# A change to a kernel

A Trainium2 kernel in Tile. Each change is traced through the code before it is run; then its result is given, and at the end why.

## The inputs

From the reference program:

~~~python
D_MODEL = 1024
BATCH = 1
SEQ = 512
DEPTH = 1
EPS = 1e-6
D_MIX = D_MODEL
HG_HEADS = 4
HG_DK = 128
HG_DV = 128
HG_WIDTH = HG_HEADS * HG_DV
HG_CHUNK = 64
NSA_HEADS = 8
NSA_KV_GROUPS = 2
NSA_HD = 64
NSA_WIDTH = NSA_HEADS * NSA_HD
NSA_KV = NSA_KV_GROUPS * NSA_HD
CMP_BLOCK = 32
CMP_STRIDE = 16
CMP_HIDDEN = 256
SEL_BLOCK = 64
N_SEL = 16
WINDOW = 512
Q_BLOCK = 128
ROPE_THETA = 10000.0
N_EXPERTS = 64
TOP_K = 8
N_GROUPS = 8
TOPK_GROUPS = 4
EXPERT_HIDDEN = 256
SHARED_HIDDEN = 256
ROUTED_SCALE = 2.5
EXPERT_BLOCK = 128
IN_SPLITS = (HG_WIDTH,) * 4 + (NSA_WIDTH,) + (NSA_KV,) * 6 + (3 * NSA_HEADS,)
IN_COLS = 4 * HG_WIDTH + NSA_WIDTH + 6 * NSA_KV + 3 * NSA_HEADS
DEPTH_2 = 2
HEAD_DIM = 64
N_Q_HEADS = 8
N_KV_HEADS = 2
ATTN_WIDTH = N_Q_HEADS * HEAD_DIM
KV_WIDTH = N_KV_HEADS * HEAD_DIM
LRU_HEADS = 4
LRU_WIDTH = LRU_HEADS * HEAD_DIM
CONV_GROUPS = 4
CONV_WIDTH = CONV_GROUPS * HEAD_DIM
MIX_WIDTH = ATTN_WIDTH + LRU_WIDTH + CONV_WIDTH
WINDOW_2 = 128
def setup_inputs(seed=0):
    out = dict(first_inputs(seed))
    for name, value in second_inputs(seed + 1).items():
        if name != "x":
            out[name + "_2"] = value
    return out
def setup_inputs(seed=0):
    import zlib
    import numpy as np
    out = dict(_drawn_inputs(seed))
    spreads = {}
    factors = {'norm1_g': 2.745,
     'hg_norm_g': 5.719,
     'cmp_pos_k': 8.0,
     'cmp_b1_k': 44.363,
     'cmp_b1_v': 43.662,
     'attn_sinks_2': 3.595,
     'lru_gate_a_b_2': 25.472,
     'lru_gate_x_b_2': 8.0,
     'g_final_2': 8.108,
     'cmp_pos_v': 6.705,
     'norm2_g': 3.924}
    for name, (base, spread) in spreads.items():
        noise = np.random.default_rng([zlib.crc32(name.encode()), seed]).standard_normal(out[name].shape)
        drawn = base * np.exp(spread * noise) if base else spread * noise
        out[name] = __import__('jax').numpy.asarray(drawn.astype(out[name].dtype))
    for name, factor in factors.items():
        out[name] = (out[name] * factor).astype(out[name].dtype)
    return out
~~~

## The kernel

This version passes the check below. Parts that the changes do not touch are left out, as marked.

~~~python
from contextlib import nullcontext
import numpy as np
import concourse.bass as bass
import concourse.tile as tile
from concourse import mybir
F32 = mybir.dt.float32
F32R = mybir.dt.float32r
BF = mybir.dt.bfloat16
I32 = mybir.dt.int32
U8 = mybir.dt.uint8
U32 = mybir.dt.uint32
AF = mybir.ActivationFunctionType
OP = mybir.AluOpType
AX = mybir.AxisListType
S = 512
D = 1024
KT = 8
EPS = 1e-6
# ... lines 19 to 24 stand in the diff
         [80] * 6 + [76] * 4 + [72] * 3 + [68] * 5 + [64] * 2 + [60] * 4 + [56] * 4 + [52] * 3 + [48] * 2 +
         [44] * 2 + [40] * 3 + [36] * 2 + [28])
HEAVY = 14
_MID = list(range(FIRST + HEAVY, NE - 1))
RANK = (list(range(FIRST)) + [_MID[i // 2] if i % 2 == 0 else _MID[-1 - i // 2] for i in range(len(_MID))]
        + list(range(FIRST, FIRST + HEAVY)) + [NE - 1])
CAP = [SLOTS[r] for r in RANK]
def const_arrays():
    half = 32
    inv = (10000.0 ** (-np.arange(half, dtype=np.float64) / half)).astype(np.float32)
    ang = (np.arange(S, dtype=np.float32)[None, :] * inv[:, None]).astype(np.float32).astype(np.float64)
    cos, sin = np.cos(ang).astype(np.float32), np.sin(ang).astype(np.float32)
# ... lines 37 to 69 left out
    cpk = np.zeros((128, 270), np.float32)
    cpk[:, 206:270] = np.array(RANK)[None, :]
    cpk[:, 0:128] = np.arange(128)[None, :]
    g = np.arange(8)
    cpk[:, 128:192] = (g[None, :] < g[:, None]).astype(np.float32).reshape(1, 64)
# ... lines 75 to 78 left out
    cpk[:, 192:204] = ids.reshape(128, 12)
    cpk[:, 204] = 512.0 + np.arange(128)
    cpk[:, 205] = -cpk[:, 204]
    cst["cpk"] = cpk
    cst["cap"] = np.broadcast_to(np.array(CAP, np.float32)[None], (128, NE)).copy()
    e = np.arange(NE)
    key = (NE - 1 - e + np.where(e < FIRST, (FIRST - e) << 20, 0)).astype(np.float32)
    kc = np.zeros((NE, NE + 2), np.float32)
    kc[:, :NE] = key[None]
    kc[:, NE] = key
    kc[:, NE + 1] = e
    cst["key"] = kc
    return cst
VEC = {}
def vec_layout(inputs):
    cols, off = [], 0
    def add(name, a):
# ... lines 96 to 99 left out
        cols.append(a)
# ... lines 101 to 120 left out
class Kern:
    def __init__(self, tc, p, dbg=None, stop=None):
        self.tc, self.nc, self.p, self.dbg, self.stop = tc, tc.nc, p, dbg or {}, stop
    def vec(self, name, i=0, n=1):
        o, _ = VEC[name]
        return self.vecs[:, o + i:o + i + n]
    def bank(self, tag):
        return self.ps.tile([128, 512], F32, name="ps_" + tag, tag=tag, bufs=self.banks[tag])
    def after(self, ins):
        return self.tc.issue_after(ins.ins) if ins is not None else nullcontext()
    def mm3(self, ps, ah, al, bh, bl, first, last):
        mm = self.nc.tensor.matmul
        mm(ps, ah, bh, start=first, stop=False)
        mm(ps, ah, bl, start=False, stop=False)
        return mm(ps, al, bh, start=False, stop=last)
    def split(self, src, hi, lo, eng=None):
        self.copied = self.nc.scalar.copy(hi, src)
        self.rest = self.nc.vector.tensor_tensor(lo, src, hi.bitcast(F32), OP.subtract)
    def raw(self):
        return self.wp.tile([128, 2048], F32, name="wraw", tag="wraw", bufs=3)
    def whl(self):
        return (self.wp.tile([128, 1024], F32R, name="whi", tag="whi"),
                self.wp.tile([128, 1024], F32R, name="wlo", tag="wlo"))
# ... lines 144 to 146 left out
    def mod_acc(self, src, cact, col0):
        nc = self.nc
        acc = self.m4.tile([128, 1024], F32, name="macc", tag="macc", bufs=3)
        for k in range(8):
            if self.mslots is not None and self.mcount % 6 < 4:
                w = self.mslots[:, self.mcount % 6]
            else:
                w = self.m4.tile([128, 1024], F32, name="mraw", tag="mraw", bufs=2)
# ... lines 155 to 165 left out
        ps = self.bank(tag)
# ... lines 167 to 174 left out
    def setup(self):
        nc, p, cp = self.nc, self.p, self.cp
        self.vecs = cp.tile([128, p["vec"].shape[1]], F32, name="vecs")
        nc.sync.dma_start(self.vecs, p["vec"])
        self.ident = cp.tile([128, 128], F32, name="ident")
        nc.sync.dma_start(self.ident, p["ident"])
        self.ones = cp.tile([128, 128], F32, name="ones")
        nc.vector.memset(self.ones, 1.0)
        self.eps = cp.tile([128, 1], F32, name="eps")
        nc.vector.memset(self.eps, EPS)
        self.identb = cp.tile([128, 128], BF, name="identb")
        nc.vector.tensor_copy(self.identb, self.ident)
        self.cpk = cp.tile([128, 334], F32, name="cpk")
        self.cact = cp.tile([128, 8], F32, name="cact")
        nc.scalar.activation(self.cact, self.vec("c", 0, 8), AF.Silu)
        self.cact2 = cp.tile([128, 8], F32, name="cact2")
        nc.scalar.activation(self.cact2, self.vec("c_2", 0, 8), AF.Silu)
    def rstd_cols(self, ss, out, first=None):
        nc = self.nc
        with self.after(first):
            sq = nc.scalar.activation(out, ss, AF.Sqrt, bias=self.eps, scale=1.0 / D)
        nc.vector.reciprocal(out, out)
        return sq
    def phase_a(self):
        nc, p, bp = self.nc, self.p, self.bp
        self.w0 = self.load_w(p["w_in"][0], 512, 256)
        xt = self.ap_.tile([128, 4, D], F32, name="xt", tag="tok")
# ... lines 202 to 204 left out
        xT = [self.big.tile([128, 4, S], F32, name="xT0", tag="big") for _ in range(2)]
        acc = self.ppl.tile([128, 2, D], F32, name="acc0", tag="pp")
        for n in range(2):
            for k in range(8):
# ... lines 209 to 211 left out
                w = w2[:, k % 2 * D:k % 2 * D + D]
                self.hold = nc.sync.dma_start(w, p["w_ada"][0, k * 128:(k + 1) * 128, (1 - n) * D:(2 - n) * D])
# ... lines 214 to 218 left out
        ss = bp.tile([128, 4], F32, name="ss1")
        junk = self.ppl.tile([128, 2048], F32, name="junk", tag="pp")
        for i in range(4):
            nc.scalar.activation(junk[:, 0:D], xt[:, i], AF.Square, accum_out=ss[:, i:i + 1])
        rstd = bp.tile([128, 4], F32, name="rstd1")
        self.rstd_cols(ss, rstd)
# ... lines 225 to 239 left out
        self.hh = self.hp.tile([128, KT, S], F32R, name="hh", tag="hh")
        self.hl = self.hp.tile([128, KT, S], F32R, name="hl", tag="hl")
        bs = self.bank("sc")
        self.ps0 = [self.bank("pj") for _ in range(2)]
        for k in range(KT):
# ... lines 245 to 248 left out
            nc.scalar.activation(self.hh[:, k], h, AF.Identity, bias=b)
            nc.vector.scalar_tensor_tensor(self.hl[:, k], h, b, self.hh[:, k].bitcast(F32), op0=OP.add,
                                           op1=OP.subtract)
        for k in range(KT):
            wh, wl = self.wk(self.w0, k)
            for a in range(2):
                c = slice(a * 128, (a + 1) * 128)
                self.mm3(self.ps0[a], wh[:, c], wl[:, c], self.hh[:, k], self.hl[:, k], k == 0, k == KT - 1)
# ... lines 257 to 263 left out
    def split_w(self, wv, n):
        out = []
        for a in range(2):
            hi, lo = self.whl()
            hv = hi[:, :4 * n].rearrange("p (k c) -> p k c", k=4)
            lv = lo[:, :4 * n].rearrange("p (k c) -> p k c", k=4)
            self.split(wv[:, 4 * a:4 * a + 4], hv, lv)
            out.append((hv, lv))
# ... lines 272 to 275 left out
    def fm(self, w, c0, n=128):
        ps = self.bank(self.pj)
        for k in range(KT):
            h, l = self.wk(w, k)
            self.mm3(ps[0:n, :], h[:, c0:c0 + n], l[:, c0:c0 + n], self.hh[:, k], self.hl[:, k], k == 0, k == KT - 1)
        return ps
    def tm(self, w, c0, n, ps, i):
        for k in range(KT):
            h, l = self.wk(w, k)
            t = slice(i * 128, (i + 1) * 128)
            self.mm3(ps, self.hh[:, k, t], self.hl[:, k, t], h[:, c0:c0 + n], l[:, c0:c0 + n], k == 0, k == KT - 1)
# ... lines 287 to 302 left out
    def b_consts(self):
# ... lines 304 to 318 left out
        nc.sync.dma_start(self.cpk[:, 0:270], p["cpk"])
        nc.sync.dma_start(self.cpk[:, 270:334], p["router_bias"][0:1, :].to_broadcast([128, 64]))
# ... lines 321 to 326 left out
        ps = self.bank("pj")
        nc.tensor.matmul(ps, self.rot, src, start=True, stop=True)
# ... lines 329 to 332 left out
    def b_mods(self):
        yield from self.mod_sub(0, 0)
        cols, rows = [], []
        for n in (3, 4, 2, 5):
            for v in self.mod_acc(self.p["w_ada"][0], self.cact, n * D):
                if v is None:
                    yield
            if n in (3, 4):
                t = self.cp.tile([128, 8], F32, name=f"mc{n}")
                self.mod_cols(v, t, self.vec("b_ada", n * 8, 8), "sc")
                cols.append(t)
            else:
                self.row_bc(v, n * D, "sc")
                rows.append(v)
# ... lines 347 to 351 left out
    def kv_proj(self, win):
# ... lines 353 to 361 left out
        for b in range(2):
            ps = self.fm(w, b * 128)
# ... lines 364 to 367 left out
            self.kr.append(k_)
# ... lines 369 to 371 left out
        for i2 in range(2):
            ps = self.bank("pj")
            for ii in range(2):
                self.tm(w, 0, 256, ps[:, ii * 256:(ii + 1) * 256], 2 * i2 + ii)
            nc.scalar.copy(self.vt[:, 2 * i2:2 * i2 + 2], ps[:].rearrange("p (i b c) -> p i b c", i=2, b=2))
            yield
    def gates_proj(self, win):
        nc, mid = self.nc, self.mid
        w = self.load_w(win, 3328, 24)
        ps = self.fm(w, 0, 24)
# ... lines 382 to 384 left out
        ps = self.bank("tr")
# ... lines 386 to 389 left out
    def tok_proj(self, win, dst, c0, fn):
        for c in range(2):
            w = self.load_w(win, c0 + 256 * c, 256)
            for i2 in range(2):
                ps = self.bank("pj")
                for ii in range(2):
                    self.tm(w, 0, 256, ps[:, ii * 256:(ii + 1) * 256], 2 * i2 + ii)
# ... lines 397 to 399 left out
    def phase_b(self):
# ... lines 401 to 405 left out
        for _ in self.hg_levels():
# ... lines 407 to 415 left out
        for n, _ in enumerate(fills()):
# ... lines 417 to 423 left out
        for c in range(2):
# ... lines 425 to 431 left out
            for tt in range(2):
                t = 2 * c + tt
                ps = self.fm(w, tt * 128)
# ... lines 435 to 448 left out
        for _ in hgt:
# ... lines 450 to 454 left out
        oh = [big.tile(F4, F32R, name="oh", tag="big") for _ in range(2)]
# ... lines 456 to 468 left out
        self.hh = self.hp.tile([128, KT, S], F32R, name="h2h", tag="hh")
        self.hl = self.hp.tile([128, KT, S], F32R, name="h2l", tag="hl")
        junk = bp.tile([128, D], F32, name="junk", tag="vt")
# ... lines 472 to 479 left out
        for h in range(2):
            for c in range(4):
                w = self.load_w(p["w_out"][0], 256 * c, 256)
                cs = slice(256 * c, 256 * (c + 1))
# ... lines 484 to 495 left out
            if h:
# ... lines 497 to 500 left out
                self.sha = [self.shared_up(0, ("sc", "sc"), "pv", [mid.tile([128, 512], F32, name="ssa", tag="pt", bufs=3)
                                                                   for _ in range(2)])]
            ss = bp.tile([128, 2], F32, name="ss2", tag="ss2", bufs=2)
            for ii in range(2):
                nc.scalar.activation(junk, self.x1[:, 2 * h + ii], AF.Square, accum_out=ss[:, ii:ii + 1])
            self.rstd_cols(ss, ss)
            h2 = self.ppl.tile([128, 2, D], F32, name="h2", tag="pp")
            for ii in range(2):
                nc.vector.tensor_scalar(h2[:, ii], self.x1[:, 2 * h + ii], ss[:, ii:ii + 1], None, op0=OP.mult)
            hs = slice(h * 256, (h + 1) * 256)
            for k in range(0, KT, 2):
                ps = self.bank("tr")
                for kk in range(2):
                    for ii in range(2):
                        c0 = (2 * kk + ii) * 128
                        nc.tensor.transpose(ps[:, c0:c0 + 128], h2[:, ii, (k + kk) * 128:(k + kk + 1) * 128], self.ident)
                t2 = mid.tile([128, 512], F32, name="h2t", tag=("kraw", "pct")[k // 2 % 2], bufs=1)
                for kk in range(2):
# ... lines 519 to 525 left out
                    self.split(t, self.hh[:, k + kk, hs], self.hl[:, k + kk, hs])
                pb = self.bank("pj" if h else "sc")
                for ii in range(2):
                    for kk in range(2):
                        c0 = (2 * ii + kk) * 128
                        nc.tensor.transpose(pb[:, c0:c0 + 128], t2[:, kk * 256 + ii * 128:kk * 256 + ii * 128 + 128],
                                            self.ident)
                nc.scalar.copy(h2[:, :, k * 128:(k + 2) * 128], pb[:].rearrange("p (i c) -> p i c", i=2))
            if h:
# ... lines 535 to 537 left out
                self.lgT = self.m4.tile([128, S], F32, name="lgT", tag="mraw", bufs=2)[0:64]
                nc.scalar.copy(self.lgT, psr[0:64, :])
            for ii in range(2):
                i = 2 * h + ii
                nc.gpsimd.dma_start(self.h2d[i * 128:(i + 1) * 128, :], h2[:, ii])
        self.dump("x1", self.x1[:])
    def compress(self, win):
# ... lines 545 to 548 left out
        for n, nm in enumerate("kv"):
            ps = self.fm(w, n * 128)
            raw = mid.tile([128, S], F32, name="kcraw", tag="kraw", bufs=1)
            nc.scalar.copy(raw, ps)
            R = self.m4.tile([128, 16, 2, 32], F32, name="R", tag="macc", bufs=3)
# ... lines 554 to 566 left out
        for nm in "kv":
            R = Rs[nm]
            w1 = [self.raw() for _ in range(2)]
# ... lines 570 to 573 left out
            pss = [self.bank("sc") for _ in range(2)]
# ... lines 575 to 608 left out
    def hg_inputs(self, win):
# ... lines 610 to 614 left out
        for c in range(2):
            if c:
                w = self.load_w(win, 768, 256)
            for a in range(2):
                h = 2 * c + a
                ps = self.fm(w, a * 128) if c else self.ps0[a]
# ... lines 621 to 626 left out
        for c in range(2):
            w = self.load_w(win, 256 * c, 256)
            for a in range(2):
                ps = self.fm(w, a * 128)
                nc.scalar.mul(QP[:, 2 * c + a], ps, 128.0 ** -0.5)
    def hg_levels(self):
# ... lines 633 to 639 left out
        def diag_level(li):
            for h in range(4):
                ps = self.bank("tr")
                for i in range(4):
                    t_ = slice(i * 128, (i + 1) * 128)
# ... lines 645 to 652 left out
        for li in range(1, 10):
# ... lines 654 to 679 left out
            for h in range(4):
                th = tv[:, h * hb:(h + 1) * hb]
                qv = QP[:, h].rearrange("p (n two m) -> p n two m", two=2, m=m)
                kv = KS[:, h].rearrange("p (n two m) -> p n two m", two=2, m=m)
                if m == 1:
                    nc.vector.tensor_tensor(qv[:, :, 1, 0], qv[:, :, 1, 0], th[:, :, 0], OP.mult)
                    nc.vector.tensor_tensor(kv[:, :, 0, 0], kv[:, :, 0, 0], th[:, :, 1], OP.mult)
                else:
                    nc.vector.tensor_tensor(qv[:, :, 1], qv[:, :, 1], th[:, :, 0:1].to_broadcast([128, hb, m]), OP.mult)
                    nc.vector.tensor_tensor(kv[:, :, 0], kv[:, :, 0], th[:, :, 1:2].to_broadcast([128, hb, m]), OP.mult)
# ... lines 690 to 702 left out
    def hg_pv(self):
        nc, bp, mid, AO, vh = self.nc, self.bp, self.mid, self.AO, self.vh
        self.hss = bp.tile([128, 4, 4], F32, name="hss")
        for i in range(4):
# ... lines 707 to 712 left out
            for h in range(4):
                junk = mid.tile([128, 128], F32, name="junkh", tag="hdn", bufs=2)
                nc.scalar.activation(junk, self.ohg[:, i, h * 128:(h + 1) * 128], AF.Square, accum_out=self.hss[:, i, h:h + 1])
    def hg_norm(self, Gt):
        nc, p = self.nc, self.p
        ss = self.hss
        ng = self.mid.tile([128, 512], F32, name="ng", tag="kraw", bufs=1)
        nc.gpsimd.dma_start(ng, p["hg_norm_g"][0:1, :].to_broadcast([128, 512]))
        nc.scalar.activation(ss, ss, AF.Sqrt, bias=self.eps, scale=1.0 / 128)
        nc.vector.reciprocal(ss, ss)
        for i in range(4):
            ov = self.ohg[:, i].rearrange("p (h e) -> p h e", h=4)
            nc.vector.tensor_tensor(ov, ov, ss[:, i, :, None].to_broadcast([128, 4, 128]), OP.mult)
            nc.vector.tensor_tensor(Gt[:, i], Gt[:, i], ng, OP.mult)
            nc.vector.tensor_tensor(self.ohg[:, i], self.ohg[:, i], Gt[:, i], OP.mult)
    def nsa_cmp(self, i, qn):
        nc, mid, bp = self.nc, self.mid, self.bp
        t_ = slice(i * 128, (i + 1) * 128)
# ... lines 731 to 757 left out
    def nsa_att(self, i, g, pct, qr):
        nc, mid, bp = self.nc, self.mid, self.bp
        t_ = slice(i * 128, (i + 1) * 128)
        nk = (i + 1) * 128
        gp = slice(g * 64, (g + 1) * 64)
# ... lines 763 to 767 left out
        for b in range(2):
# ... lines 769 to 772 left out
            for t in range(4):
# ... lines 774 to 777 left out
                nc.scalar.activation(pp[:, t, 0:nk], ps[:, 0:nk], AF.Exp, bias=mx[:, t:t + 1], scale=-1.0,
                                     accum_out=sm[:, t:t + 1])
# ... lines 780 to 797 left out
    def row_bc(self, acc, col0, tag):
        nc = self.nc
        b = self.m4.tile([128, D], F32, name="brow", tag="mraw", bufs=2)
        nc.gpsimd.dma_start(b, self.p["b_ada"][0:1, col0:col0 + 1024].to_broadcast([128, 1024]))
        for a in range(2):
            cs = slice(a * 512, (a + 1) * 512)
            ps = self.bank(tag)
            nc.tensor.matmul(ps, self.ones, acc[:, cs], start=True, stop=True)
            nc.vector.tensor_tensor(acc[:, cs], ps, b[:, cs], OP.add)
    def load_gu(self, gu, n=0, first=None):
        nc = self.nc
        if len(gu.shape) == 3:
            gv = gu.rearrange("o k c -> (o k) c").rearrange("(p k) c -> p k c", p=128)
        else:
            gv = gu.rearrange("(k p) c -> p k c", p=128)
        if n % 4 == 0:
            pieces = []
            for a in range(2):
                w = self.raw() if a or first is None else first
                nc.sync.dma_start(w[:].rearrange("p (k c) -> p k c", k=4), gv[:, 4 * a:4 * a + 4])
                pieces += [w[:, 0:1024], w[:, 1024:2048]]
            return pieces
        tag = ("hh", "hl", "tok")[n % 4 - 1]
        w = (self.ap_ if tag == "tok" else self.hp).tile([128, 4096], F32, name="wbig", tag=tag)
        for a in range(2):
            nc.sync.dma_start(w[:, a * 2048:(a + 1) * 2048].rearrange("p (k c) -> p k c", k=4), gv[:, 4 * a:4 * a + 4])
        return [w[:, b * 1024:(b + 1) * 1024] for b in range(4)]
    def load_dn(self, dn, n=0):
        if len(dn.shape) == 3:
            dv = dn.rearrange("o k c -> (o k) c").rearrange("(p k) c -> p k c", p=128)
        else:
            dv = dn.rearrange("(k p) c -> p k c", p=128)
        w = self.raw() if n % 4 == 0 else self.cpool.tile([128, 2048], F32, name="dnraw", tag="dnraw", bufs=DNRAW)
        self.loaded = self.nc.sync.dma_start(w[:].rearrange("p (k c) -> p k c", k=2), dv)
        return w
    def gu_piece(self, raws, n):
        hi, lo = self.whl()
        self.split(raws[n], hi, lo)
        v = "p (k c) -> p k c"
        return hi[:].rearrange(v, k=2), lo[:].rearrange(v, k=2)
    def dn_piece(self, raws, half):
        hi, lo = self.whl()
        v = "p (k c) -> p k c"
        hv, lv = hi[:].rearrange(v, k=2), lo[:].rearrange(v, k=2)
        src = raws[:].rearrange(v, k=2)[:, :, half * 512:(half + 1) * 512]
# ... lines 843 to 847 left out
    def expert_act(self, ps, scale, m, split=None):
        nc, c = self.nc, self.cpool
        s = c.tile([128, 256], F32, name="es", tag="es", bufs=2)[0:m]
        self.silu = nc.scalar.activation(s, ps[0:m, 0:256], AF.Silu)
        a = c.tile([128, 256], F32, name="ea", tag="ea", bufs=2)[0:m]
        self.last = nc.vector.scalar_tensor_tensor(a, s, scale[0:m], ps[0:m, 256:512], op0=OP.mult, op1=OP.mult)
        pst = self.bank("at")
        with self.after(self.mark2):
            for k in range(2):
                nc.tensor.transpose(pst[:, k * 128:k * 128 + m], a[:, k:256:2], self.ident[0:m, 0:m])
        src = pst[:, 0:256].rearrange("p (k t) -> p k t", k=2)[:, :, 0:m]
        if not split:
            af = c.tile([128, 2, 128], F32, name="eaf", tag="eaf", bufs=2)
            self.turned = self.turned[1:] + [nc.scalar.copy(af[:, :, 0:m], src)]
            return af, None, None
        ah = c.tile([128, 2, 128], F32R, name="eah", tag="eaf", bufs=2)
        al = c.tile([128, 2, 128], F32R, name="eal", tag=split)
        self.split(src, ah[:, :, 0:m], al[:, :, 0:m])
        self.turned = self.turned[1:] + [self.copied]
        return None, ah, al
    def shared_up(self, h, banks, tbank, tmp, first=None):
        nc = self.nc
        pss = [self.bank(t) for t in banks]
        for n in range(4):
            with self.tc.issue_after(first) if first is not None and n == 3 else nullcontext():
                gh, gl = self.gu_piece(self.shg, n)
            for ii in range(2):
                t = slice((2 * h + ii) * 128, (2 * h + ii + 1) * 128)
                for j in range(2):
                    k = 2 * n + j
                    self.mm3(pss[ii], self.hh[:, k, t], self.hl[:, k, t], gh[:, j], gl[:, j], k == 0, k == KT - 1)
        ahl = self.m4.tile([128, 2, 2, 2, 128], F32R, name="sha", tag="mraw", bufs=2)
        for ii in range(2):
            s, a = tmp[ii][:, 0:256], tmp[ii][:, 256:512]
            nc.scalar.activation(s, pss[ii][:, 0:256], AF.Silu)
            nc.vector.tensor_tensor(a, s, pss[ii][:, 256:512], OP.mult)
# ... lines 884 to 886 left out
            self.split(pst[:, 0:256].rearrange("p (k t) -> p k t", k=2), ahl[:, 0, ii], ahl[:, 1, ii])
        return ahl
    def shared_down(self):
# ... lines 890 to 892 left out
        ys = [self.m4.tile([128, D], F32, name="sy", tag="macc", bufs=3) if i % 2 else
              c.tile([128, D], F32, name="sy", tag="ey", bufs=2) for i in range(4)]
        for half in range(2):
            cs = slice(half * 512, (half + 1) * 512)
            dh, dl = self.dn_piece(self.shd, half)
            for i in range(4):
                ahl = self.sha[i // 2]
                ps = self.bank("dn")
                for k in range(2):
                    self.mm3(ps, ahl[:, 0, i % 2, k], ahl[:, 1, i % 2, k], dh[:, k], dl[:, k], k == 0, k == 1)
                nc.vector.tensor_tensor(ys[i][:, cs], ps, self.g2[:, cs], OP.mult)
                if half:
                    nc.gpsimd.dma_start(self.accd[1][i * 128:(i + 1) * 128, :], ys[i])
    def phase_c(self):
        nc, p, c = self.nc, self.p, self.cpool
        hh, hl = self.hh, self.hl
        accd = [self.dp.tile([S, D], F32, name=f"acc{n}d") for n in range(2)]
        self.mark = self.mark2 = self.mark3 = None
        self.onesb = c.tile([128, 128], BF, name="onesb")
        self.tri = c.tile([128, 128], BF, name="tri")
        self.iob = c.tile([128, 128], BF, name="iob")
        iof, glow, bias = self.cpk[:, 0:128], self.cpk[:, 128:192].rearrange("p (a b) -> p a b", a=8), self.cpk[:, 270:334]
        self.ids = self.cpk[:, 192:204].rearrange("p (i n) -> p i n", i=4)
        self.dmy = self.cpk[:, 204:206]
        nc.vector.memset(self.onesb, 1.0)
        nc.vector.tensor_scalar(self.tri, iof, self.ids[:, 0, 0:1], None, op0=OP.is_gt)
        nc.vector.tensor_copy(self.iob, iof)
        key = c.tile([NE, NE + 2], F32, name="key")
        nc.sync.dma_start(key, p["key"])
# ... lines 922 to 928 stand in the diff
            self.ring.append(r)
        psl = self.bank("tr")
        for i in range(4):
            nc.tensor.transpose(psl[:, i * 64:(i + 1) * 64], self.lgT[:, i * 128:(i + 1) * 128], self.ident[0:64, 0:64])
        E4 = [128, 4, 64]
        def t4(name, dt=F32):
            return c.tile(E4, dt, name=name, tag=name)
        def f(t_):
            return t_[:].rearrange("p i e -> p (i e)")
        sco = t4("sco")
        sig = nc.scalar.activation(f(sco), psl[:, 0:256], AF.Sigmoid)
        cho = t4("cho")
# ... lines 941 to 951 left out
        nc.vector.tensor_tensor(ce, other, own, OP.is_equal)
# ... lines 953 to 970 left out
        nc.vector.tensor_scalar(f(sel), f(sel), -3e38, None, op0=OP.is_equal)
# ... lines 972 to 980 left out
        self.widx = c.tile([128, NE], F32, name="widx")
        self.iidx = c.tile([128, NE], I32, name="iidx")
# ... lines 983 to 986 left out
        self.sha.append(self.shared_up(1, ("gu", "gu"), "gu", [c.tile([128, 512], F32, name="ssa", tag="th", bufs=2)
                                                               for _ in range(2)], sig.ins))
# ... lines 989 to 991 left out
        for j in range(4):
            nc.tensor.matmul(cps[0:NE, 0:64], self.onesb[:, 0:NE], selb[:, j], start=j == 0, stop=j == 3)
        cpc = self.bank("at")
        for j in range(4):
            nc.tensor.matmul(cpc[0:NE, 0:1], selb[:, j], self.onesb[:, 0:1], start=j == 0, stop=j == 3)
        ccol = c.tile([NE, 2], F32, name="ccol")
        nc.vector.tensor_copy(ccol[:, 0:1], cpc[0:NE, 0:1])
        nc.vector.scalar_tensor_tensor(ccol[:, 1:2], ccol[:, 0:1], 64.0, key[:, NE:NE + 1], op0=OP.mult, op1=OP.add)
        rank = c.tile([NE, NE + 1], F32, name="rank")
        nc.vector.scalar_tensor_tensor(rank[:, 0:NE], cps[0:NE, 0:64], 64.0, key[:, 0:NE], op0=OP.mult, op1=OP.add)
        nc.vector.tensor_scalar(rank[:, 0:NE], rank[:, 0:NE], ccol[:, 1:2], None, op0=OP.is_gt)
        nc.vector.tensor_reduce(rank[:, NE:NE + 1], rank[:, 0:NE], AX.X, OP.add)
        perm = c.tile([NE, NE], F32, name="perm")
        nc.vector.tensor_scalar(perm, self.cpk[0:NE, 206:270], rank[:, NE:NE + 1], None, op0=OP.is_equal)
        for src in (sel, wt):
            pst = self.bank("tr")
            for i in range(4):
                nc.tensor.transpose(pst[0:NE, i * 128:(i + 1) * 128], src[:, i], self.ident)
            sT = c.tile([NE, S], F32, name="sT", tag="tl", bufs=2)
            nc.scalar.copy(sT, pst[0:NE, :])
            pso = self.bank("dn")
# ... lines 1013 to 1016 left out
        self.pos, self.RH = self.positions(sel, selb, NE), self.columns(wt, cho, NE)
# ... lines 1018 to 1020 left out
        nc.tensor.matmul(cpp[0:1, 0:64], key[:, NE + 1:NE + 2], perm, start=True, stop=True)
        nc.tensor.matmul(cpp[0:1, 64:128], ccol[:, 0:1], perm, start=True, stop=True)
        self.order = c.tile([1, NE], I32, name="order")
# ... lines 1024 to 1031 left out
        for n in range(NE):
            if n % 2 == 0 and n + 6 < NE:
                with self.after(self.last):
                    self.slots(n + 6, 2, self.pos, self.RH)
            e = slice(n, n + 1) if n < FIRST else bass.ds(self.order_at(self.order[0:1, n:n + 1]), 1)
            gu = self.load_gu(p["w_exp_gu"][0, e], n)
            dns.append(self.load_dn(p["w_exp_dn"][0, e], n))
            pg = self.routed_up(self.ring[n % 4], gu, CAP[n])
            if n + 4 < NE:
                self.gather(n + 4)
            if pend is not None:
                self.routed_down(*pend[1], dns[n - 1], self.iidx[:, n - 1:n], CAP[n - 1], n - 1)
            pend = e, self.expert_act(pg, self.widx[:, n:n + 1], CAP[n], {NE - 2: "sco", NE - 1: "mk"}.get(n))
        self.routed_down(*pend[1], dns[NE - 1], self.iidx[:, NE - 1:NE], CAP[NE - 1], NE - 1)
        self.fin = self.raw()[:, 0:D]
        with self.after(self.loaded):
            nc.sync.dma_start(self.fin, p["final_g"][None, :].to_broadcast([128, D]))
        self.pre = []
        for c0, ins in zip((0, 2816), self.turned):
# ... lines 1051 to 1056 stand in the diff
                                   skip_runtime_bounds_check_because="the order is a permutation of the experts")
    def gather(self, n):
        self.gather_rows(self.ring[n % 4], self.iidx[:, n:n + 1], CAP[n])
    def gather_rows(self, g, i_ap, cap):
        self.nc.gpsimd.indirect_dma_start(out=g[0:cap], out_offset=None, in_=self.h2d[:],
                                          in_offset=bass.IndirectOffsetOnAxis(ap=i_ap[0:cap], axis=0),
                                          bounds_check=S - 1, oob_is_err=False)
    def positions(self, sel, selb, n):
        nc, c = self.nc, self.cpool
        ps = self.bank("sl")
        for i in range(4):
            for j in range(i + 1):
# ... lines 1069 to 1087 left out
    def slots(self, e0, n, pos, RH):
        ps = self.bank("sl")
        for e in range(e0, e0 + n):
            self.slot_sums(ps[:, (e - e0) * 6:(e - e0) * 6 + 6], pos[:, :, e], RH[:, :, e])
        self.slot_lists(ps, n, self.widx[:, e0:e0 + n], self.iidx[:, e0:e0 + n])
    def slot_sums(self, ps, pos, rh):
        nc = self.nc
        for i in range(4):
            oh = self.cpool.tile([128, 128], BF, name="oh1", tag="oh1", bufs=4)
            nc.vector.tensor_scalar(oh, self.iob, pos[:, i:i + 1], None, op0=OP.is_equal)
            nc.tensor.matmul(ps, oh, rh[:, i], start=i == 0, stop=i == 3)
    def slot_lists(self, ps, n, widx, iidx):
# ... lines 1100 to 1109 left out
        nc.vector.tensor_tensor(iidx, t[:, :, 2], u, OP.add)
    def overflow(self):
        nc, c, p, tc = self.nc, self.cpool, self.p, self.tc
        most = nc.values_load(self.cnt[0:1, 64:65], min_val=0, max_val=S)
        with tc.If(most > 0):
            with tc.For_i(0, NE, 1) as n:
                n_e = nc.values_load(self.cnt[0:1, bass.ds(n, 1)], min_val=0, max_val=S)
                with tc.If(n_e > 0):
                    e = bass.ds(self.order_at(self.order[0:1, bass.ds(n, 1)]), 1)
                    pos = c.tile([128, 4], F32, name="ovp", tag="ovp")
                    nc.vector.tensor_copy(pos, self.pos[:, :, bass.ds(n, 1)].rearrange("p i o -> p (i o)"))
                    rh = c.tile([128, 4, 6], BF, name="ovr", tag="ovr")
                    nc.vector.tensor_copy(rh, self.RH[:, :, bass.ds(n, 1), :].rearrange("p i o n -> p (i o) n"))
                    cap = c.tile([128, 1], F32, name="ovc", tag="ovc")
                    nc.vector.tensor_copy(cap, self.cap[:, bass.ds(n, 1)])
                    nc.vector.tensor_scalar(pos, pos, cap, None, op0=OP.subtract)
                    for r in range(-(-(S - min(CAP)) // 128)):
                        if r:
                            nc.vector.tensor_scalar(pos, pos, -128.0, None, op0=OP.add)
                        ps = self.bank("sl")
                        self.slot_sums(ps[:, 0:6], pos, rh)
                        wi = c.tile([128, 1], F32, name="ovw", tag="ovw")
# ... lines 1132 to 1141 stand in the diff
        tl = c.tile([128, KT, 128], F32R, name="tl", tag="tl", bufs=2)
        for a in range(2):
            ps = self.bank("tr")
            for k in range(4):
                with self.after(self.mark):
                    nc.tensor.transpose(ps[:, k * 128:k * 128 + m], g[0:m, 4 * a + k:D:8], self.ident[0:m, 0:m])
            pv = ps[:].rearrange("p (k t) -> p k t", k=4)[:, :, 0:m]
            self.split(pv, th[:, 4 * a:4 * a + 4, 0:m], tl[:, 4 * a:4 * a + 4, 0:m])
        pg = self.bank("gu")
        for n in range(4):
            gh, gl = self.gu_piece(gu, n)
            self.mark3 = self.copied
            for j in range(2):
                k = 2 * n + j
                mm = self.mm3(pg[0:m], th[:, k, 0:m], tl[:, k, 0:m], gh[:, j], gl[:, j], k == 0, k == KT - 1)
                if k == 2:
                    self.mark = mm
        return pg
    def routed_down(self, af, ah, al, dn, i_ap, m, n):
        nc, c = self.nc, self.cpool
        if af is not None and n % 2:
            y = self.m4.tile([128, D], F32, name="ey", tag="macc", bufs=3)
        else:
            y = c.tile([128, D], F32, name="ey", tag="ey" if af is not None else "th", bufs=2)
        dv = dn[:].rearrange("p (k c) -> p k c", k=2)
        for half in range(2):
            cs = slice(half * 512, (half + 1) * 512)
            ps = self.bank("dn")
            if af is None:
                dh, dl = self.dn_piece(dn, half)
                for k in range(2):
                    self.mark2 = self.mm3(ps[0:m], ah[:, k, 0:m], al[:, k, 0:m], dh[:, k], dl[:, k], k == 0, k == 1)
            else:
# ... lines 1175 to 1189 stand in the diff
        hh = self.hp.tile([128, KT, S], F32R, name="dhh", tag="hh")
        hl = self.hp.tile([128, KT, S], F32R, name="dhl", tag="hl")
        w = d.tile([128, 1], F32, name="sqw", tag="sqw", bufs=1)
        seq = [nc.scalar.sqrt(w, self.eps)]
        st = [d.tile([128, 6], F32, name="ss3", tag="ss3", bufs=2) for _ in range(2)]
# ... lines 1195 to 1201 stand in the diff
            with self.after(seq[-1]):
                seq.append(nc.scalar.activation(y, z, AF.Square, accum_out=ss[:, 2 + i:3 + i]))
        def turned(h):
            for k in range(0, KT, 2):
                ps = self.bank("fm" if h == 0 else "dn")
                for kk in range(2):
                    for i in range(2):
                        c0 = (2 * kk + i) * 128
                        nc.tensor.transpose(ps[:, c0:c0 + 128], area[:, 2 * h + i, (k + kk) * 128:(k + kk + 1) * 128],
                                            self.ident)
                with self.after(seq[-1] if h == 0 else None):
                    cp = nc.scalar.copy(self.xT[:, k:k + 2, h * 256:(h + 1) * 256], ps[:].rearrange("p (k s) -> p k s", k=2))
            if h == 0:
                seq.append(cp)
        def first(h):
            r, q, rq = (st[h][:, 2 * j:2 * j + 2] for j in range(3))
            seq.append(self.rstd_cols(r, r, seq[-1]))
            nc.vector.tensor_tensor(rq, r, r, OP.mult)
            nc.vector.tensor_tensor(q, q, rq, OP.mult)
        def second(h):
            r, q, rq = (st[h][:, 2 * j:2 * j + 2] for j in range(3))
            seq.append(self.rstd_cols(q, q, seq[-1]))
# ... lines 1224 to 1233 left out
        with self.tc.high_priority():
# ... lines 1235 to 1242 left out
            self.norm_half(0, A, B, b0[:, 0:256], hh, hl)
# ... lines 1244 to 1246 left out
            self.norm_half(1, A, B, b1[:, 0:256], hh, hl)
        for h, ps in enumerate((b0, b1)):
            t = self.th("sq", "sq", 3)
# ... lines 1250 to 1255 left out
        self.hh, self.hl = hh, hl
        self.first = 3
    def mod_sub(self, l, s):
        nc, cp = self.nc, self.cp
        src = self.p["w_mod_2"][l]
        res = []
        for n in range(3):
            col0 = (3 * s + n) * D
            acc = None
            for v in self.mod_acc(src, self.cact2, col0):
                acc = v
                if v is None:
                    yield
            t = cp.tile([128, 8], F32, name="modc", tag="modc", bufs=12)
            self.mod_cols(acc, t, self.vec("b_mod", l * 72 + (3 * s + n) * 8, 8), self.mt)
            res.append(t)
# ... lines 1272 to 1281 left out
    def tick(self):
        if self.mg is not None:
# ... lines 1284 to 1288 left out
    def t2(self, name):
        return self.dpool.tile([128, S], F32, name=name, tag="t2", bufs=4)
    def th(self, name, tag, n):
        return self.dpool.tile([128, 256], F32, name=name, tag=tag, bufs=n)
    def new_stats(self):
        self.ssp = []
    def sq_add(self, k, h):
        nc = self.nc
        x = self.xT[:, k, h * 256:(h + 1) * 256]
        t = self.th("sq", "sq", 3)
        nc.scalar.square(t, x)
        if k == 0:
            self.ssq = t
            w = self.dpool.tile([128, 1], F32, name="sqw", tag="sqw", bufs=1)
# ... lines 1303 to 1305 left out
        else:
            self.ssp.append(self.bank("sm"))
# ... lines 1308 to 1311 left out
    def rstd_bank(self, h):
        nc, d = self.nc, self.dpool
        r = d.tile([128, 2], F32, name="rs", tag="rs", bufs=2)
        self.rstd_cols(self.ssp[h][:, 0:2], r)
        ps = self.bank("sm")
# ... lines 1317 to 1320 left out
    def norm_h(self, A, B):
        nc = self.nc
        hh = self.hp.tile([128, KT, S], F32R, name="dhh", tag="hh")
        hl = self.hp.tile([128, KT, S], F32R, name="dhl", tag="hl")
        for h in range(2):
            if h:
                self.rs.append(self.rstd_bank(1))
            self.norm_half(h, A, B, self.rs[h], hh, hl)
        self.hh, self.hl = hh, hl
        self.first = 3
    def norm_half(self, h, A, B, rs, hh, hl):
        nc, hs = self.nc, slice(h * 256, (h + 1) * 256)
        for k in range(KT):
            t = self.th("hn", "hn", 3)
            a, b = A[:, k:k + 1], B[:, k:k + 1]
            nc.vector.scalar_tensor_tensor(t, self.xT[:, k, hs], a, rs, op0=OP.mult, op1=OP.mult)
            nc.scalar.activation(hh[:, k, hs], t, AF.Identity, bias=b)
            self.hold = nc.vector.scalar_tensor_tensor(hl[:, k, hs], t, b, hh[:, k, hs].bitcast(F32), op0=OP.add,
                                                       op1=OP.subtract)
    def fmh(self, w, c0):
        if self.first <= 0:
            return self.fm(w, c0)
        self.first -= 1
        ps = self.bank("fm")
        for h in range(2):
            hs = slice(h * 256, (h + 1) * 256)
            for k in range(KT):
                wh, wl = self.wk(w, k)
                self.mm3(ps[:, hs], wh[:, c0:c0 + 128], wl[:, c0:c0 + 128], self.hh[:, k, hs], self.hl[:, k, hs],
                         k == 0, k == KT - 1)
        return ps
    def ffn(self, gu, dn, G, late):
        nc, d = self.nc, self.dpool
        f0 = 0
        ah, al = self.ah, self.al
        for gi, nf in enumerate((8, 8, 6)):
            n = 0
            for pr in range(nf // 2):
                c0 = (f0 + 2 * pr) * 128
                if self.pre is not None:
                    wg, wu = (self.split_w(w, 256) for w in self.pre)
                    self.pre = None
                else:
                    wg = self.load_w(gu, c0, 256)
                    wu = self.load_w(gu, 2816 + c0, 256)
                for j in range(2):
# ... lines 1367 to 1371 left out
                    self.split(s, ah[:, n], al[:, n])
# ... lines 1373 to 1377 left out
            self.down(dn, f0, list(range(nf)), G, gi == 2)
            f0 += nf
    def down(self, dn, f0, order, G, last):
# ... lines 1381 to 1384 left out
        for h in range(2 if last else 1):
            N = 256 if last else S
            hs = slice(h * 256, h * 256 + N)
            for dp in range(4):
                w = self.raw()
                wv = w[:, :nf * 256].rearrange("p (k c) -> p k c", k=nf)
                nc.sync.dma_start(wv, dn[f0 * 128:(f0 + nf) * 128].rearrange("(k p) c -> p k c", p=128)[:, :, dp * 256:(dp + 1) * 256])
                ps = [self.bank("dn")[:, 0:N], self.bank("dn")[:, 0:N]]
                for b in range(2):
                    k0, k1 = 4 * b, min(4 * b + 4, nf)
                    hi, lo = self.whl()
                    n = k1 - k0
                    hv = hi[:, :n * 256].rearrange("p (k c) -> p k c", k=n)
                    lv = lo[:, :n * 256].rearrange("p (k c) -> p k c", k=n)
                    self.split(wv[:, k0:k1], hv, lv)
                    for j in range(2):
                        cs = slice(j * 128, (j + 1) * 128)
                        for n in range(k0, k1):
                            k = order[n]
                            self.mm3(ps[j], hv[:, k - k0, cs], lv[:, k - k0, cs], ah[:, k, hs], al[:, k, hs],
# ... lines 1405 to 1414 left out
    def d_setup(self):
        nc, p, d = self.nc, self.p, self.cp
# ... lines 1417 to 1440 left out
    def mixer(self, l, G):
        nc, p, d = self.nc, self.p, self.dpool
        win = p["w_in_2"][l]
        wv2 = win.rearrange("(k p) c -> p k c", p=128)
        area = self.ap_.tile([128, 4096], F32, name="mxa", tag="tok")
        q = area[:, 0:2048].rearrange("p (t s) -> p t s", t=4)
        v = area[:, 2048:2560].rearrange("p (i c) -> p i c", i=4)
        kk = self.m4.tile([128, 1024], F32, name="kk", tag="mraw", bufs=2)[:, 0:S]
        swab = self.m4.tile([128, 1024], F32, name="swab", tag="mraw", bufs=2)[:].bitcast(BF).rearrange(
# ... lines 1450 to 1471 left out
        for ps in proj2(768):
# ... lines 1473 to 1475 left out
            lxps.append(t)
        for ps in proj2(1024):
            t = mx("gl")
            nc.scalar.activation(t[:, 0:S], ps, AF.Gelu_apprx_tanh)
            gls.append(t)
        lru = []
        for c in range(2):
            lxp = lxps[c]
            if c == 0:
                lc, na, ig = (area[:, 2560 + 512 * n:3072 + 512 * n] for n in range(3))
# ... lines 1486 to 1491 left out
            lru.append((lc, na, ig))
        w = self.load_w(win, 512, 256)
        ps = self.fmh(w, 0)
        nc.scalar.copy(kk, ps)
        for c in range(2):
            lc, na, ig = lru[c]
            for n, (dst, bn) in enumerate(((na, "ga_b"), (ig, "gx_b"))):
                ps = self.bank("fm")
# ... lines 1500 to 1502 left out
        nc.scalar.copy(vf, self.fm(w, 128))
        ps = self.bank("sm")
# ... lines 1505 to 1507 left out
        for c in range(2):
# ... lines 1509 to 1515 left out
            for tt in range(2):
                nc.scalar.copy(q[:, 2 * c + tt], self.fm(w, tt * 128))
        for c in range(2):
# ... lines 1519 to 1532 left out
            self.split(gl, ah[:, 4 + c], al[:, 4 + c])
# ... lines 1534 to 1536 left out
        for ps in proj2(1536):
# ... lines 1538 to 1540 left out
            scps.append(t)
        for c, ps in enumerate(proj2(1792)):
            nc.vector.tensor_tensor(scps[c][:, 2:514], scps[c][:, 2:514], ps, OP.mult)
        for c, ps in enumerate(proj2(1280)):
# ... lines 1545 to 1550 left out
            self.split(sc, ah[:, 6 + c], al[:, 6 + c])
        self.down(p["w_out_2"][l], 0, [0, 1, 2, 3, 6, 7, 4, 5], G, True)
    def swa(self, l, i, q, kk, v, swab):
        nc, d = self.nc, self.dpool
        t_ = slice(i * 128, (i + 1) * 128)
# ... lines 1556 to 1559 left out
        pp = [self.m4.tile([128, 4, 256], F32, name="swp", tag="macc", bufs=3) for _ in range(2)]
        for h in range(0, 8, 2):
            ps = self.bank("dn")[:, 0:2 * nk].rearrange("p (t k) -> p t k", t=2)
            g = h // 4
            gp = slice(g * 64, (g + 1) * 64)
# ... lines 1565 to 1571 left out
            for a in range(2):
                nc.scalar.activation(pp[g][:, (h + a) % 4, 0:nk], ps[:, a], AF.Exp, bias=nm[:, h + a:h + a + 1],
                                     scale=0.125, accum_out=sm[:, h + a:h + a + 1])
# ... lines 1575 to 1579 left out
        for g in range(2):
            gp = slice(g * 64, (g + 1) * 64)
# ... lines 1582 to 1588 left out
            for j in range(nj):
# ... lines 1590 to 1594 left out
                pts.append(pt)
# ... lines 1596 to 1599 left out
        self.split(pso[:].rearrange("p (k s) -> p k s", k=4), self.ah[:, 0:4, t_], self.al[:, 0:4, t_])
    def phase_d(self):
# ... lines 1602 to 1605 left out
        self.ah = self.dpool.tile([128, KT, S], F32R, name="ah")
        self.al = self.dpool.tile([128, KT, S], F32R, name="al")
        for l in range(2):
            for s in range(3):
# ... lines 1610 to 1613 left out
                self.mslots = self.ap_.tile([128, 4, D], F32, name="mw", tag="tok") if todo else None
# ... lines 1615 to 1621 left out
                while self.mg is not None:
# ... lines 1623 to 1626 left out
        for h in range(2):
            rs = self.rstd_bank(h) if h else self.rs[0]
            ys = []
# ... lines 1630 to 1646 left out
def body(tc, p, dbg=None, stop=None):
    K = Kern(tc, p, dbg, stop)
    PS = bass.MemoryType.PSUM
    with tc.tile_pool(name="cst", bufs=1) as K.cp, \
            tc.tile_pool(name="wts", bufs=3) as K.wp, \
            tc.tile_pool(name="hT", bufs=1) as K.hp, \
            tc.tile_pool(name="tok", bufs=1) as K.ap_, \
            tc.tile_pool(name="m4", bufs=2) as K.m4, \
# ... lines 1655 to 1674 left out
        with tc.tile_pool(name="psd", bufs=1, space=PS, reuse_waits="tile") as K.ps, \
                tc.tile_pool(name="dpool", bufs=1, reuse_waits="tile") as K.dpool:
# ... lines 1677 to 1700 left out
~~~

## The check

Each version is built for the chip and then run in the instruction-level simulator with its race detector on. The run must end, and the outputs must be finite and agree with the reference within bounds. A version can fail by a data race, a semaphore race, a deadlock, NaN or inf, wrong values, a read of memory that it has not written, or a refusal by the build. The simulator fills memory that was never written with NaN and refuses most reads of bytes that still belong to an earlier tile. Tile gives a tile its slot at its first write; tiles of one tag take their slots in the order in which the code first writes them, while other ready work may be reordered; a deadlock over slots is found when the kernel is built.

## Change 1, to the kernel above

~~~diff
--- before.py
+++ after.py
@@ -19,6 +19,7 @@
 NEG = -1e30
 DNRAW = 3
 MXB = 7
+KEEP = 2
 NE = 64
 FIRST = 3
 SLOTS = [128] * FIRST + ([128] * 3 + [120] + [112] + [108] + [104] + [100] * 2 + [96] * 2 + [92] * 2 + [88] * 4 + [84] * 3 +
@@ -922,7 +923,7 @@
         self.cap = c.tile([128, NE], F32, name="cap")
         nc.sync.dma_start(self.cap, p["cap"])
         self.accd = accd
-        self.ring = []
+        self.ring, self.kept = [], []
         for n in range(4):
             r = c.tile([128, D], F32, name=f"ring{n}", tag="ring", bufs=4)
             nc.vector.memset(r, 0.0)
@@ -1051,6 +1052,8 @@
             with self.after(ins):
                 self.pre.append(self.load_raw(p["w_ffn1_gu_2"][0], c0, 256, nc.scalar))
         self.mark = self.mark2 = self.mark3 = None
+        self.idf = self.cp.tile([128, KEEP], F32, name="idf")
+        nc.vector.tensor_copy(self.idf, self.iidx[:, NE - KEEP:NE])
         self.overflow()
     def order_at(self, ap):
         return self.nc.values_load(ap, [mybir.EngineType.SP], min_val=0, max_val=NE - 1,
@@ -1132,10 +1135,10 @@
                         ii = c.tile([128, 1], I32, name="ovi", tag="ovi")
                         self.slot_lists(ps, 1, wi, ii)
                         self.mark = self.mark2 = self.mark3 = None
-                        gu, dn = self.load_gu(p["w_exp_gu"][0, e], 1), self.load_dn(p["w_exp_dn"][0, e], 1)
+                        gu, dn = self.load_gu(p["w_exp_gu"][0, e], 2), self.load_dn(p["w_exp_dn"][0, e], 1)
                         g = self.ring[0]
                         self.gather_rows(g, ii, 128)
-                        self.routed_down(*self.expert_act(self.routed_up(g, gu, 128), wi, 128), dn, ii, 128, r)
+                        self.routed_down(*self.expert_act(self.routed_up(g, gu, 128), wi, 128), dn, ii, 128, 0)
     def routed_up(self, g, gu, m):
         nc, c = self.nc, self.cpool
         th = c.tile([128, KT, 128], F32R, name="th", tag="th", bufs=2)
@@ -1175,15 +1178,39 @@
                 for k in range(2):
                     self.mark2 = nc.tensor.matmul(ps[0:m], af[:, k, 0:m], dv[:, k, cs], start=k == 0, stop=k == 1)
             nc.vector.tensor_tensor(y[0:m, cs], ps[0:m], self.g2[0:m, cs], OP.mult)
+        if n >= NE - KEEP:
+            hi, lo = self.whl()
+            self.split(y[0:m], hi[0:m], lo[0:m])
+            self.kept.append((hi, lo))
+            return
         nc.gpsimd.indirect_dma_start(out=self.accd[n % 2][:], in_=y[0:m], in_offset=None, compute_op=OP.add,
                                      out_offset=bass.IndirectOffsetOnAxis(ap=i_ap[0:m], axis=0),
                                      bounds_check=S - 1, oob_is_err=False)
+    def add_kept(self, i):
+        nc = self.nc
+        oh = self.dpool.tile([128, KEEP, 128], F32R, name="oz", tag="hn", bufs=3)
+        for n in range(KEEP):
+            m = CAP[NE - KEEP + n]
+            nc.vector.tensor_scalar(oh[0:m, n], self.cpk[0:m, 0:128], 128.0 * i, self.idf[0:m, n:n + 1], op0=OP.add,
+                                    op1=OP.is_equal)
+        y = self.ys[i]
+        nc.vector.tensor_tensor(y, y, self.zs[:, i], OP.add)
+        for half in range(2):
+            cs = slice(half * 512, (half + 1) * 512)
+            ps = self.bank(("dn", "fm")[i % 2])
+            for n in range(KEEP):
+                m = CAP[NE - KEEP + n]
+                for w in range(2):
+                    nc.tensor.matmul(ps, oh[0:m, n], self.kept[n][w][0:m, cs], start=n + w == 0,
+                                     stop=n == KEEP - 1 and w == 1)
+            nc.vector.tensor_tensor(y[:, cs], y[:, cs], ps, OP.add)
     def moe_end(self, A, B):
         nc, p, d = self.nc, self.p, self.dpool
         area, fg = self.ap_.tile([128, 4, D], F32, name="fin", tag="tok"), self.fin
-        ys = [self.m4.tile([128, D], F32, name="mo", tag=t, bufs=b) for t, b in (("macc", 3),) * 2 + (("mraw", 2),) * 2]
+        ys = self.ys = [self.m4.tile([128, D], F32, name="mo", tag=t, bufs=b)
+                        for t, b in (("mraw", 2),) * 2 + (("macc", 3),) * 2]
         self.xT = d.tile([128, KT, S], F32, name="xT")
-        zs = self.hp.tile([128, 4, D], F32, name="mo2", tag="hh")
+        zs = self.zs = self.hp.tile([128, 4, D], F32, name="mo2", tag="hh")
         for i in range(4):
             for dst, src in ((ys[i], self.accd[0]), (zs[:, i], self.accd[1])):
                 nc.sync.dma_start(dst, src[i * 128:(i + 1) * 128, :])
@@ -1195,7 +1222,7 @@
         def sums(n):
             y, z, i, ss = ys[n], area[:, n], n % 2, st[n // 2]
             junk = hl[:, 2 * n:2 * n + 2].rearrange("p k s -> p (k s)")
-            nc.vector.tensor_tensor(y, y, zs[:, n], OP.add)
+            self.add_kept(n)
             with self.after(seq[-1]):
                 seq.append(nc.scalar.activation(junk, y, AF.Square, accum_out=ss[:, i:i + 1]))
             nc.vector.tensor_tensor(z, y, fg, OP.mult)
~~~

### Trace

1. Hunks in order.
- `KEEP = 2`: kept experts are n = 62 and 63.
- `self.kept` starts as an empty list.
- New `idf` [128, 2] F32 in `cp`, copied from `iidx[:, 62:64]` before `overflow()`.
- Overflow: `load_gu(..., 2)` moves the weights from tag `hh` to `hl`; the `routed_down` index becomes 0 instead of `r`, so `accd[0]` and tag `ey` are always used.
- `routed_down`: for n >= 62, `y[0:m]` is split into `whi`/`wlo` tiles and no scatter is issued.
- New `add_kept(i)`: `oz` [128, 2, 128] F32R on tag `hn`, banks `dn`/`fm`, four matmuls per half.
- `ys` tags reorder to `mraw, mraw, macc, macc`; `sums` calls `add_kept(n)`.

2. Capacities. The `SLOTS` list sums to 3 + 61 = 64 entries (3+1+1+1+1+2+2+2+4+3 = 20, then 6+4+3+5+2+4+4+3+2+2+3+2+1 = 41). `_MID` is 17..62, 46 entries, so `RANK` is 3 + 46 + 14 + 1 = 64 long. RANK[49..62] = 3..16 and RANK[63] = 63. CAP[63] = SLOTS[63] = 28. SLOTS[3..5] = 128, [6] = 120, [7] = 112, [8] = 108, [9] = 104, [10,11] = 100, [12,13] = 96, [14,15] = 92, [16] = 88, so CAP[62] = 88.

3. Who writes `iidx[:, 62:64]`? `slots(n + 6, 2, ...)` runs for even n with n + 6 < 64; n = 56 writes columns 62 and 63 through `slot_lists`, whose last line `tensor_tensor(iidx, t[:, :, 2], u, OP.add)` covers all 128 partitions. The copy to `idf` comes later and converts I32 to F32. Token ids below 512 are exact. Empty slots: `cpk[:, 204] = 512.0 + arange(128)` holds the dummy ids, which agrees with `bounds_check=S - 1`; the lines combining them (1100 to 1109) are left out.

4. The one-hot. `tensor_scalar(oh[0:m, n], cpk[0:m, 0:128], 128.0 * i, idf[0:m, n:n+1], add, is_equal)` gives oh[s, t] = (t + 128i == id[s]). For i = 0 the range is 0..127, for i = 3 it is 384..511, so an id of 512 or more matches nothing. `cpk` and `idf` live in `cp`, which spans all phases. One immediate and one F32 pointer scalar, all SBUF from partition 0, are legal. VectorE writing an F32R tile already occurs for `lo` in `split`, and 0.0 and 1.0 are exact in any rounding.

5. The matmuls. lhsT `oh[0:m, n]` is [m, 128], rhs `kept[n][w][0:m, cs]` is [m, 512], output [128, 512], one bank. Both operands are F32R and start at partition 0. `start=n + w == 0` parses as `(n + w) == 0`, true only for (0, 0); `stop` is true only for (1, 1). The Trainium skill, "PSUM — Partial Sum Buffer", states that the first-flag matmul clears the written bits of the bank on the quadrants it writes and later ones accumulate. All four write 128 partitions × 512 columns, so K = 88 and K = 28 accumulate in one clean group: hi + lo of both experts. Only rows 0:m are read, the rows `split` wrote.

6. Can a zero in the one-hot meet a NaN? This is new: the scatter skipped empty slots, while the matmul multiplies their rows by 0. Those rows come from `ring`, which is `memset(r, 0.0)` and later holds gathered finite rows, scaled by `widx`. The contents of `widx` for empty slots are formed in left-out lines from one-hot sums in `slot_sums`, which are 0 where no position matches. No printed line divides by them, so nothing shown makes them non-finite.

7. Slots of `whi`/`wlo` (pool `wts`, bufs=3). Both kept experts take the `af is None` path (`split` "sco", "mk"). Write order at the loop's end: trip 63 `gu_piece` ×4, `dn_piece(62)` ×2, kept 0, `dn_piece(63)` ×2, kept 1. After kept 0, two slots rotate. Each `dn_piece` tile is released by its own `mm3`. Kept 1 needs a slot after half 0 of expert 63 is released, which needs nothing later. Two slots are then held, one rotates.

8. Does one rotating slot suffice in `overflow`? `routed_up` does `gu_piece(n)` then its matmuls, four times in sequence; piece n+1 needs only the matmuls of piece n. `expert_act` has no `split` there, so `routed_down` uses `af` and no `whl`. The marks are reset to None at each r, so `self.after(self.mark2)` adds no edge against this order. One slot serialises without a cycle.

9. After `overflow`. `ffn` has `wg, wu = (self.split_w(w, 256) for w in self.pre)`, four `whl` pairs, needing kept released. Kept is last read in `add_kept(3)`. Does `add_kept` depend on a later `whl`? It needs `oz` (`hn`, 3 slots), `ys`, `zs` and banks. The whi copies sit on ScalarE later in program order than `sums`. Tag `hn`: `oz` is 1024 bytes per partition, the same as `th("hn")` [128, 256] F32, same bufs=3, each released after its 8 matmuls. Interleaving with `norm_half(0)` is harmless if the `oz` tiles are first written before its `hn` tiles, since tiles of one tag take their slots in that order. The call order (1235 to 1246) is partly left out.

10. Tag `hh`: `zs` holds the single slot until `add_kept(3)` adds `zs[:, 3]`; `dhh` is first written in `norm_half(0)`. The add stays inside `sums(n)`, as its first data operation on `y`, so its position relative to `norm_half` is unchanged. Banks: each `ps` is freed by the following `tensor_tensor`, which has one PSUM input. `turned(0)` uses `fm` and `turned(1)` uses `dn`, each freed by its copy; whether `b0`/`b1` hold these tags is in left-out lines.

11. `ys` tags. Counts stay two `mraw` (bufs=2) and two `macc` (bufs=3). Earlier `mraw` holders (`lgT`, `sha`) end in phase C. Expert 63 uses tag `th` for `y`, so the last `macc` tile first written in the loop is the `y` of expert 61, released by its scatter.

12. Overflow tags. n = 2 gives `("hh","hl","tok")[1]` = `hl`; its last holder is expert 62's weights (62 % 4 = 2), released by `routed_up(62)`. `dn` still uses n = 1, `dnraw`. With index 0, `n >= NE - KEEP` is false, so overflow rows still scatter.

13. Scatters into `accd[0]` across r. The Trainium skill, "DMA: Bandwidth & Descriptors", warns that an accumulating DMA loses a concurrent write to the same bytes. `accd` is a pool tile, so successive scatters are ordered as write after write by Tile, and the loads in `moe_end` follow them. Overflow tokens of experts 62 and 63 have positions at or above CAP and go to `accd[0]`; positions below CAP arrive through `add_kept`. No token is counted twice, and y = accd0 + accd1 + kept keeps the total.

14. Space grows by the 8 data bytes per partition of `idf`, one padded tile.

15. No printed line yields a fault. The riskiest new access is the matmul read of `self.kept[n][w][0:m, cs]`, held across the overflow block and the pool change; `wts` is opened in the outer `with`, and `self.split(y[0:m], hi[0:m], lo[0:m])` writes exactly those rows. The remaining risk is a slot cycle over `whi`/`wlo` or `dn`/`fm` in left-out lines. The forecast is a pass.

Verdict before the run: it passes the check (chance of passing: 77 in 100).

### Result

The version deadlocked.

~~~text
DeadlockException: Deadlock detected!
Tile wraw_12179 (needed by I-12180, InstDMACopy from kernel.py::263) is waiting for a slot of tag 'wraw' (without tag= or offset=, a tile's tag is its name) of pool 'wts' (bufs=3); all of that tag's slots are held by wraw_11230, wraw_11232, wraw_11234.
Tile whi_11338 (needed by I-11252, BassTileConditionalBlock from kernel.py::1117) is waiting for a slot of tag 'whi' (without tag= or offset=, a tile's tag is its name) of pool 'wts' (bufs=3); only 2 of that tag's slots are held (by whi_11186, whi_11226), but this control-flow block can't start until as many are free as its body uses.
If the tiles on a line above must be live at the same time, raise bufs= for their tag or give some of them another tag.
  line 1724, in kernel: with tile.TileContext(nc, schedule_with_timeline_sim=True) as tc:
~~~

## Trying a fix

The second line of the message names the fault: the conditional block of `overflow` cannot start, since `whi_11186` and `whi_11226`, likely the two kept `hi` tiles, leave one of three `whi` slots. Its body calls `gu_piece` four times a pass, and a block reserves slots before it starts, so step 8's rotation through one slot does not apply. The kept tiles are freed only in `add_kept`, behind the block. `self.kept.append((hi, lo))` set it off; `wlo` has the same slip. The held `wraw` tiles, likely `fin` and the two `pre`, are a consequence. The kept rows need room that the block does not reserve: plain F32 rows take 4 KiB per expert, the unused half of the `fin` tile and the third `macc` slot.

~~~diff
--- before.py
+++ after.py
@@ -1045,5 +1045,5 @@
             pend = e, self.expert_act(pg, self.widx[:, n:n + 1], CAP[n], {NE - 2: "sco", NE - 1: "mk"}.get(n))
         self.routed_down(*pend[1], dns[NE - 1], self.iidx[:, NE - 1:NE], CAP[NE - 1], NE - 1)
-        self.fin = self.raw()[:, 0:D]
+        self.fin = self.fin[:, 0:D]
         with self.after(self.loaded):
             nc.sync.dma_start(self.fin, p["final_g"][None, :].to_broadcast([128, D]))
@@ -1163,5 +1163,8 @@
     def routed_down(self, af, ah, al, dn, i_ap, m, n):
         nc, c = self.nc, self.cpool
-        if af is not None and n % 2:
+        if n == NE - KEEP:
+            self.fin = self.raw()
+            y = self.fin[:, D:2 * D]
+        elif n % 2 and (af is not None or n == NE - 1):
             y = self.m4.tile([128, D], F32, name="ey", tag="macc", bufs=3)
         else:
@@ -1180,7 +1183,5 @@
             nc.vector.tensor_tensor(y[0:m, cs], ps[0:m], self.g2[0:m, cs], OP.mult)
         if n >= NE - KEEP:
-            hi, lo = self.whl()
-            self.split(y[0:m], hi[0:m], lo[0:m])
-            self.kept.append((hi, lo))
+            self.kept.append(y)
             return
         nc.gpsimd.indirect_dma_start(out=self.accd[n % 2][:], in_=y[0:m], in_offset=None, compute_op=OP.add,
@@ -1189,5 +1190,5 @@
     def add_kept(self, i):
         nc = self.nc
-        oh = self.dpool.tile([128, KEEP, 128], F32R, name="oz", tag="hn", bufs=3)
+        oh = self.dpool.tile([128, KEEP, 128], F32, name="oz", tag="hn", bufs=3)
         for n in range(KEEP):
             m = CAP[NE - KEEP + n]
@@ -1201,7 +1202,5 @@
             for n in range(KEEP):
                 m = CAP[NE - KEEP + n]
-                for w in range(2):
-                    nc.tensor.matmul(ps, oh[0:m, n], self.kept[n][w][0:m, cs], start=n + w == 0,
-                                     stop=n == KEEP - 1 and w == 1)
+                nc.tensor.matmul(ps, oh[0:m, n], self.kept[n][0:m, cs], start=n == 0, stop=n == KEEP - 1)
             nc.vector.tensor_tensor(y[:, cs], y[:, cs], ps, OP.add)
     def moe_end(self, A, B):
~~~

No `whi` or `wlo` tile outlives its products, so the block can reserve all three of each. `fin` already spans the block; no new `macc` tile is allocated in it, and one kept tile plus two of `ys` fill its three slots. No storage is added. F32 matmuls with 512 columns already occur in `routed_down`. The remaining risks are a left-out `macc` user and a second cycle over `hn` or the banks in `moe_end`. A pass is likely. Chance of passing: 77 in 100.

The patched version passed the check.

The pass confirms that `overflow` can start once no kept tile sits in `whi` or `wlo`; it was not run on a chip. The patch cures the fault. It gives up the F32R pair for F32 rows and holds a `macc` slot until `add_kept`. More slots for `whi` and `wlo`, at 8 KiB per partition for one more of each, were not tried; no message gives how many the body would then use. Storing the rows in F32 and placing them in `fin` and `macc` were tested only together.

## Why change 1 failed

The deciding rule comes from the message: for a tag whose tiles in the body are all allocated there, as `whi` and `wlo` here, a control-flow block starts only when as many of the tag's slots are free as its body uses. Before the change, the matmuls that read each `whi` and `wlo` tile came before `self.overflow()`, so all of these slots could be free when the block started.

On a chip. The build stops while the instructions are being ordered, so no program exists and nothing reaches a chip.

The trace in hindsight. Step 8 went wrong: "One slot serialises without a cycle." Step 7 counted correctly that two of three slots stay held. Step 8 then treated the body of `overflow` as straight-line code, where piece n+1 waits only for the matmuls of piece n.

The printed lines `with tc.If(most > 0):`, `with tc.For_i(0, NE, 1) as n:` and `with tc.If(n_e > 0):` show a control-flow block. The step did not ask how many `whi` slots it claims on entry. With `min(CAP)` at 28, the range over `r` has four rounds, each with four `gu_piece` calls.

Step 15 was wrong that "No printed line yields a fault", and it placed the remaining `whi`/`wlo` risk "in left-out lines", but the `gu_piece` calls, the block and the late readers were all printed. The counts in steps 2 and 7 hold on recount.

To carry over. When a change keeps a tile alive across a `tc.If` or `tc.For_i` block, list the tags whose tiles in the block's body are all allocated there and compare what the body uses, counted at most as bufs, with bufs minus the slots held across it. Rotation through one free slot, valid in unrolled code, does not let a block start whose body uses more slots of that tag, where the tag's tiles in the body are all allocated there.
